# A change to a kernel

A Trainium2 kernel in Tile. Each change is traced through the code before it is run; then its result is given, and at the end why.

## The inputs

From the reference program:

~~~python
D_MODEL = 1024
BATCH = 1
SEQ = 2048
DEPTH = 1
CHUNK = 64
N_PREV_CHUNKS = 8
BAND = N_PREV_CHUNKS + 1
D_MIX = D_MODEL
HEAD_DIM = 64
ATTN_WIDTH = D_MIX // 2
N_ATTN_HEADS = ATTN_WIDTH // HEAD_DIM
CONV_WIDTH = D_MIX // 4
CONV_K = 3
POOL_WIDTH = D_MIX - ATTN_WIDTH - CONV_WIDTH
POOL_WINDOWS = (2, 4, 8, 16)
N_POOL_GROUPS = len(POOL_WINDOWS)
POOL_GROUP = POOL_WIDTH // N_POOL_GROUPS
REL_CLIP = 128
D_IN = 3 * ATTN_WIDTH + 3 * CONV_WIDTH + POOL_WIDTH
D_FF = 4 * D_MODEL
EPS = 1e-6
NEG_INF = -1e30
kernel_name = "hybrid_chunked_attn_conv_pool_trunk"
_drawn_inputs = setup_inputs
def setup_inputs(seed: int = 0) -> dict:
    key = jax.random.key(seed)
    ks = jax.random.split(key, 13)
    f32 = jnp.float32
    L = DEPTH
    x = jax.random.normal(ks[0], (BATCH, SEQ, D_MODEL), f32)
    norm1_g = 1.0 + 0.05 * jax.random.normal(ks[1], (L, D_MODEL), f32)
    w_in = jax.random.normal(ks[2], (L, D_MODEL, D_IN), f32) * D_MODEL ** -0.5
    q_norm_g = 1.0 + 0.05 * jax.random.normal(ks[3], (L, HEAD_DIM), f32)
    k_norm_g = 1.0 + 0.05 * jax.random.normal(ks[4], (L, HEAD_DIM), f32)
    rel_bias = 0.1 * jax.random.normal(ks[5], (L, N_ATTN_HEADS, 2 * REL_CLIP + 1), f32)
    conv_w = jax.random.normal(ks[6], (L, CONV_K, CONV_WIDTH), f32) * CONV_K ** -0.5
    pool_w = jax.random.normal(ks[7], (L, N_POOL_GROUPS, POOL_GROUP, POOL_GROUP), f32) * POOL_GROUP ** -0.5
    pool_scale = 0.5 + 0.1 * jax.random.normal(ks[8], (L, POOL_WIDTH), f32)
    w_out = jax.random.normal(ks[9], (L, D_MIX, D_MODEL), f32) * D_MIX ** -0.5
    norm2_g = 1.0 + 0.05 * jax.random.normal(ks[10], (L, D_MODEL), f32)
    w_mlp1 = jax.random.normal(ks[11], (L, D_MODEL, D_FF), f32) * D_MODEL ** -0.5
    w_mlp2 = jax.random.normal(ks[12], (L, D_FF, D_MODEL), f32) * D_FF ** -0.5
    return {"x": x, "norm1_g": norm1_g, "w_in": w_in, "q_norm_g": q_norm_g,
            "k_norm_g": k_norm_g, "rel_bias": rel_bias, "conv_w": conv_w,
            "pool_w": pool_w, "pool_scale": pool_scale, "w_out": w_out,
            "norm2_g": norm2_g, "w_mlp1": w_mlp1, "w_mlp2": w_mlp2}
def setup_inputs(seed=0):
    import zlib
    import numpy as np
    out = dict(_drawn_inputs(seed))
    spreads = {}
    factors = {'q_norm_g': 8.0, 'k_norm_g': 8.0, 'rel_bias': 8.0}
    for name, (base, spread) in spreads.items():
        noise = np.random.default_rng([zlib.crc32(name.encode()), seed]).standard_normal(out[name].shape)
        drawn = base * np.exp(spread * noise) if base else spread * noise
        out[name] = __import__('jax').numpy.asarray(drawn.astype(out[name].dtype))
    for name, factor in factors.items():
        out[name] = (out[name] * factor).astype(out[name].dtype)
    return out
~~~

## The kernel

This version passes the check below. Parts that the changes do not touch are left out, as marked.

~~~python
from contextlib import ExitStack
import concourse.bass as bass
import concourse.tile as tile
from concourse import mybir
from concourse.masks import make_identity
from concourse._compat import with_exitstack
F32 = mybir.dt.float32
F32R = mybir.dt.float32r
F16 = mybir.dt.float16
BF16 = mybir.dt.bfloat16
AF = mybir.ActivationFunctionType
ALU = mybir.AluOpType
AX = mybir.AxisListType
PSUM = bass.MemoryType.PSUM
DRAM = bass.MemoryType.DRAM
P = 128
D = 1024
S = 2048
H = 8
HD = 64
FF = 4096
EPS = 1e-6
NEG = -1e30
TB = 512
NB = S // TB
NT = TB // P
KT = D // P
TM = 1024
PSC = 16384.0
WOPS, RAWS, TMPS = 12, 7, 7
C_G1, C_G2, C_QG, C_KG, C_CW, C_PS, C_FB = 0, 8, 16, 17, 18, 24, 26
NCOL = 34
RATE, RATE0 = 0.95, 0.45
AHEAD = 1500
GAP = 0.0
CPW = lambda gp, ve, g, half: {"hi": gp.tensor_copy}
OPW = lambda gp, ve, g, half: {}
AHEADW = 2
TK, TY = 't', 't'
ORDERED = ("PE",)
LEAD = 2
EARLY = (0, 3, 5, 6)
WIN = (2, 4, 8, 16)
SPILLS = (6, 10, 14, 18)
WORDER = ("a11", "s2", "s3", "s1", "a12", "a22", "s4")
def follow(tc, ins, earlier):
    tc.add_manual_dep(ins, earlier, mybir.DependencyInfo(mybir.DependencyClass.NoSync, mybir.DependencyReason.DATA), reason="order")
class InOrder:
    def __init__(self, tc):
        nc = tc.nc
        self.tc, self.last = tc, {}
        self.engines = [{"PE": nc.tensor, "ACT": nc.scalar, "DVE": nc.vector, "POOL": nc.gpsimd}[e].engine for e in ORDERED]
        self.seen = len(nc.cur_bb.bb.instructions)
    def mark(self):
        new = self.tc.nc.cur_bb.bb.instructions[self.seen :]
        self.seen += len(new)
        for ins in new:
            if ins.engine in self.engines:
                if ins.engine in self.last:
                    follow(self.tc, ins, self.last[ins.engine])
                self.last[ins.engine] = ins.name
# ... lines 62 to 74 left out
    for _ in side:
        order.mark()
@with_exitstack
def trunk(ctx, tc, xT, cols, cinv, w_qkv, w_cp, w_out, w1, w2, nbias, pool_w, outT):
    nc = tc.nc
    sc, ve, te, gp, sy = nc.scalar, nc.vector, nc.tensor, nc.gpsimd, nc.sync
    const = ctx.enter_context(tc.tile_pool(name="const", bufs=1))
    dram = ctx.enter_context(tc.tile_pool(name="dram", bufs=1, space=DRAM))
    sm = ctx.enter_context(tc.tile_pool(name="sm", bufs=2))
    low, high = ExitStack(), ExitStack()
    psd = low.enter_context(tc.tile_pool(name="psd", bufs=2, space=PSUM))
    psa = high.enter_context(tc.tile_pool(name="psa", bufs=1, space=PSUM, side="right"))
    wraw = low.enter_context(tc.tile_pool(name="wraw", bufs=3))
    wsp = low.enter_context(tc.tile_pool(name="wsp", bufs=4))
    po = low.enter_context(tc.tile_pool(name="po", bufs=1))
    p1 = high.enter_context(tc.tile_pool(name="p1", bufs=1, side="right"))
    scr = high.enter_context(tc.tile_pool(name="scr", bufs=3, side="right"))
    hd = high.enter_context(tc.tile_pool(name="hd", bufs=2, side="right"))
    def pd(name, tag="d"):
        if tag == "d":
            return psd.tile([P, 512], F32, tag="d", name=name)
        return psa.tile([P, 512], F32, tag=tag, bufs=3 if tag == "t" else 1, name=name)
    def pbig(name, tag):
        return psa.tile([P, 2, 512], F32, tag=tag, bufs=1, name=name)
    ident = const.tile([P, P], F32, name="ident")
    make_identity(nc, ident)
    col = const.tile([P, NCOL], F32, name="col")
    sy.dma_start(col, cols)
    cin = const.tile([P, 2, 16], F32, name="cin")
    sy.dma_start(cin, cinv)
    ones = const.tile([P, 1], F32, name="ones")
    ve.memset(ones, 1.0)
    ones16 = const.tile([P, 1], BF16, name="ones16")
    ve.memset(ones16, 1.0)
    qgs = const.tile([P, 1], F32, name="qgs")
    ve.scalar_tensor_tensor(out=qgs, in0=col[:, C_QG : C_QG + 1], scalar=0.125, in1=col[:, C_KG : C_KG + 1], op0=ALU.mult, op1=ALU.mult)
    x2d = dram.tile([KT, P, S], F32, name="x2d")
    r2d = dram.tile([NB, P, TB], F32, name="r2d")
    bd = dram.tile([H, P, 640], F32, name="bd")
    kd = dram.tile([H, P, S], F32, name="kd")
    vd = dram.tile([2, H, P, NT * 2 * HD], F16, name="vd")
    def load_w(src, name, shape, hi=None, lo=None):
        raw = wraw.tile([P, 512], F32, tag="raw", name="r" + name)
        sy.dma_start(raw, src)
        w = wsp.tile([P, 2, 512], F32R, tag="w", name=name)
        (hi or sc.copy)(w[:, 0], raw)
        (lo or ve).tensor_tensor(out=w[:, 1], in0=raw, in1=w[:, 0].bitcast(F32), op=ALU.subtract)
        return w.rearrange("p s (a b) -> p s a b", a=shape)
    class Ahead:
        def __init__(self, loads):
            self.loads, self.ready = iter(loads), []
        def next(self):
            while len(self.ready) <= AHEADW:
                f = next(self.loads, None)
                if f is None:
                    break
                self.ready.append(f())
            return self.ready.pop(0)
    def mm3(out, ah, al, bh, bl, start, stop):
        te.matmul(out, ah, bh, start=start, stop=False)
        te.matmul(out, ah, bl, start=False, stop=False)
        te.matmul(out, al, bh, start=False, stop=stop)
    def rsqrt(pool, a, n, tag):
        s = pool.tile([P, n], F32, tag=tag + "s", name=tag + "s")
        sc.activation(s, a, AF.Sqrt)
        r = pool.tile([P, n], F32, tag=tag + "r", name=tag + "r")
        ve.reciprocal(r, s)
        t = pool.tile([P, n], F32, tag=tag + "t", name=tag + "t")
        ve.tensor_tensor(out=t, in0=r, in1=r, op=ALU.mult)
        ve.tensor_tensor(out=t, in0=t, in1=a, op=ALU.mult)
        ve.tensor_scalar(t, t, -0.5, 1.5, op0=ALU.mult, op1=ALU.add)
        ve.tensor_tensor(out=r, in0=r, in1=t, op=ALU.mult)
        return r
    def scratch(name):
        return scr.tile([P, 512], F32, tag="s", name=name)
    pw = p1.tile([P, 2, 2, P], F32R, name="pw")
# ... lines 151 to 154 left out
    ve.tensor_tensor(out=pw[:, 1], in0=pwv, in1=pw[:, 0].bitcast(F32), op=ALU.subtract)
    z = p1.tile([P, 2, 2 + TB], F32, name="z")
    uh = p1.tile([P, 2, 16 + TB], F32, name="uh")
    ve.memset(z[:, :, 0:2], 0.0)
    ve.memset(uh[:, :, 0:16], 0.0)
    def bias_tables():
        for h in range(H):
            t = hd.tile([P, 640], F32, tag="bias", bufs=2, name=f"bi{h}")
            ve.memset(t[:, :384], 0.0)
            ve.memset(t[64:128, 0:64], NEG)
            nb = scratch(f"nb{h}")
            sy.dma_start(nb[:, :256], nbias[h])
            ve.tensor_scalar(t[:, 384:640], nb[:, :256], col[:, C_FB + h : C_FB + h + 1], None, op0=ALU.subtract)
            ve.memset(t[0:64, 576:640], NEG)
            sy.dma_start(bd[h], t)
    def sumsq(acc, src, first, pool):
        if first:
            sc.activation(acc, src, AF.Square)
        else:
            q = pool.tile([P, TB + 16], F32, tag="win", bufs=2, name="sq")[:, :TB] if pool is scr else pool.tile([P, 512], F32, tag="sq", bufs=1, name="sq")
            sc.activation(q, src, AF.Square)
            gp.tensor_tensor(out=acc, in0=acc, in1=q, op=ALU.add)
    def token_cols(acc, name):
        t = pd(name)
        for i in range(NT):
            te.matmul(t[:, i : i + 1], acc[:, i * P : (i + 1) * P], ones, start=True, stop=True)
        c = sm.tile([P, NT], F32, tag="ms", name=name + "c")
        ve.tensor_scalar(c, t[:, :NT], 1.0 / D, EPS, op0=ALU.mult, op1=ALU.add)
        return c
    def row_bcast(cs, name):
        t = pd(name)
        for i in range(NT):
            te.matmul(t[:, i * P : (i + 1) * P], cs[:, i : i + 1].broadcast_to([P, P]), ident, start=True, stop=True)
        return t
    vsc = const.tile([P, 2], F32, name="vsc")
    vacc = p1.tile([P, 512], F32, name="vacc")
    def power_above(p):
        big = const.tile(list(p.shape), F32, name=f"big{p.shape[1]}")
        r = const.tile(list(p.shape), F32, name=f"pow{p.shape[1]}")
        ve.tensor_scalar(big, p, 16777216.0, None, op0=ALU.mult)
        ve.tensor_tensor(out=r, in0=big, in1=p, op=ALU.add)
        ve.tensor_tensor(out=r, in0=r, in1=big, op=ALU.subtract)
        ve.tensor_tensor(out=r, in0=r, in1=p, op=ALU.max)
        ve.reciprocal(big, r)
        return r, big
    def value_norms(k):
        raw = scr.tile([P, 512], F32, tag="x", bufs=5, name=f"vw{k}")
        sy.dma_start(raw, w_qkv[2, k])
        g = col[:, C_G1 + k : C_G1 + k + 1]
        q = vacc if k == 0 else scr.tile([P, TB + 16], F32, tag="win", bufs=2, name=f"vq{k}")[:, :TB]
        sc.activation(q, raw, AF.Square, scale=g)
        if k:
            gp.tensor_tensor(out=vacc, in0=vacc, in1=q, op=ALU.add)
    def value_scale():
        t = pd("vn")
        te.matmul(t, ones.broadcast_to([P, P]), vacc, start=True, stop=True)
        m = const.tile([P, 1], F32, name="vm")
        ve.tensor_reduce(out=m, in_=t, axis=AX.X, op=ALU.max)
        ve.tensor_scalar(m, m, 1.05, 1e-30, op0=ALU.mult, op1=ALU.max)
        sc.activation(m, m, AF.Sqrt)
        r, inv = power_above(m)
        ve.tensor_scalar(vsc[:, 0:1], inv, 1024.0, None, op0=ALU.mult)
        ve.tensor_scalar(vsc[:, 1:2], r, 1.0 / (1024.0 * PSC), None, op0=ALU.mult)
    cn = const.tile([P, FF // P], F32, name="cn")
    sq2 = const.tile([P, 64], F32, name="sq2")
    exps = []
    def paced(square):
        if exps:
            follow(tc, square.ins, exps[-1].ins.name)
    def survey():
        def norms(f0, group):
            t = pd(f"cn{f0}")
            for i in range(8):
                te.matmul(t[:, i : i + 1], group[:, i], ones16, start=True, stop=True)
            ve.tensor_copy(cn[:, f0 : f0 + 8], t[:, 0:8])
        full = None
        for ft in range(FF // P):
            if ft % 8 == 0:
                group = scr.tile([P, 8, P], BF16, tag="pg", bufs=2, name=f"pg{ft}")
            qs = []
            for half in range(2):
                raw = scr.tile([P, 512], F32, tag="x", bufs=5, name=f"pr{ft}_{half}")
                sy.dma_start(raw, w1[ft, half])
                q = scr.tile([P, 4, P], BF16, tag="pq", bufs=3, name=f"pq{ft}_{half}")
                paced(sc.activation(q.rearrange("p a b -> p (a b)"), raw, AF.Square))
                qs.append(q)
            q = qs[0]
            gp.tensor_tensor(out=q, in0=q, in1=qs[1], op=ALU.add)
            gp.tensor_tensor(out=q[:, :2], in0=q[:, :2], in1=q[:, 2:], op=ALU.add)
            gp.tensor_tensor(out=group[:, ft % 8], in0=q[:, 0], in1=q[:, 1], op=ALU.add)
            if ft % 8 == 2 and full:
                norms(*full)
            if ft % 8 == 7:
                full = (ft - 7, group)
            yield
        yield
        norms(*full)
        for i in range(64):
            raw = scr.tile([P, 512], F32, tag="x", bufs=5, name=f"ps{i}")
            sy.dma_start(raw, w2[i // 16, (i // 2) % 8, i % 2])
            q = scr.tile([P, 512], BF16, tag="pq", bufs=3, name=f"pt{i}")
            paced(sc.activation(q, raw, AF.Square, accum_out=sq2[:, i : i + 1]))
            if i % 2:
                yield
    surveyed = survey()
    g2s = const.tile([P, KT], F32, name="g2s")
    gpow = const.tile([P, 1], F32, name="gpow")
    sw = const.tile([P, 2], F32, name="sw")
    beta = const.tile([P, 1], F32, name="beta")
    def gain_scale():
        m = const.tile([P, 1], F32, name="mg")
        gg = const.tile([P, KT], F32, name="ggs")
        g = col[:, C_G2 : C_G2 + KT]
        ve.tensor_tensor(out=gg, in0=g, in1=g, op=ALU.mult)
        ve.tensor_reduce(out=m, in_=gg, axis=AX.X, op=ALU.max)
        t = pd("mg")
        te.matmul(t[:, :P], m.broadcast_to([P, P]), ident, start=True, stop=True)
        ve.tensor_reduce(out=m, in_=t[:, :P], axis=AX.X, op=ALU.max)
# ... lines 273 to 276 left out
        ve.tensor_scalar(g2s, g, inv, 256.0, op0=ALU.mult, op1=ALU.mult)
    def scales():
        for _ in surveyed:
            pass
        m = const.tile([P, 4], F32, name="m")
        ve.tensor_reduce(out=m[:, 0:1], in_=cn, axis=AX.X, op=ALU.max)
        ve.tensor_reduce(out=m[:, 1:2], in_=sq2, axis=AX.X, op=ALU.max)
        t = pd("mx")
        for i in range(2):
            te.matmul(t[:, i * P : (i + 1) * P], m[:, i : i + 1].broadcast_to([P, P]), ident, start=True, stop=True)
        ve.tensor_reduce(out=m[:, 0:2], in_=t[:, : 2 * P].rearrange("p (i q) -> p i q", i=2), axis=AX.X, op=ALU.max)
        ve.tensor_scalar(m[:, 0:2], m[:, 0:2], 1.05, 1e-30, op0=ALU.mult, op1=ALU.max)
        p = const.tile([P, 2], F32, name="p")
        sc.activation(p, m[:, 0:2], AF.Sqrt)
        p, big = power_above(p)
        ve.tensor_scalar(sw, big, 8192.0, None, op0=ALU.mult)
        ve.tensor_tensor(out=m[:, 3:4], in0=p[:, 0:1], in1=gpow, op=ALU.mult)
        ve.tensor_tensor(out=m[:, 3:4], in0=m[:, 3:4], in1=m[:, 3:4], op=ALU.mult)
        ve.tensor_scalar(m[:, 3:4], m[:, 3:4], 2.0**-17, None, op0=ALU.mult)
        ve.tensor_tensor(out=beta, in0=m[:, 3:4], in1=p[:, 1:2], op=ALU.mult)
    xd = dram.tile([2, 4, 7, P, 1024], F16, name="xd")
    OPS = ("b11", "t2", "t3", "t1", "b21", "t4", "b22")
    def early_operands():
        for k in range(4):
            q = {}
            for n in range(2):
                rr = scr.tile([P, 512], F32, tag="x", bufs=5, name=f"er{k}_{n}")
                sy.dma_start(rr, r2d[n])
                for half in range(2):
                    kk = k + 4 * half
                    t = scr.tile([P, 512], F32, tag="x", bufs=5, name=f"e{k}_{half}{n}")
                    sy.dma_start(t, x2d[kk, :, n * 512 : n * 512 + 512])
                    ve.scalar_tensor_tensor(out=t, in0=t, scalar=g2s[:, kk : kk + 1], in1=rr, op0=ALU.mult, op1=ALU.mult)
                    q[half, n] = t
                    yield
            def put(src, op):
                t = scr.tile([P, 2, 512], F16, tag="pg", bufs=2, name=f"e{op}_{k}")
                sc.copy(t[:, 0], src)
                ve.tensor_tensor(out=t[:, 1], in0=src, in1=t[:, 0], op=ALU.subtract)
                sy.dma_start(xd[0, k, OPS.index(op)], t.rearrange("p a b -> p (a b)"))
            b11, b12, b21, b22 = q[0, 0], q[0, 1], q[1, 0], q[1, 1]
            put(b11, "b11")
            gp.tensor_tensor(out=b11, in0=b12, in1=b11, op=ALU.subtract)
            gp.tensor_tensor(out=b12, in0=b22, in1=b12, op=ALU.subtract)
            yield
            put(b21, "b21")
            put(b22, "b22")
            gp.tensor_tensor(out=b22, in0=b22, in1=b11, op=ALU.subtract)
            yield
            put(b11, "t1")
            put(b12, "t3")
            gp.tensor_tensor(out=b21, in0=b21, in1=b22, op=ALU.subtract)
            yield
            put(b22, "t2")
            put(b21, "t4")
            yield
    def block(b, prev_out):
        t0 = b * TB
        xgs = [p1.tile([P, 2, TB], F32R, tag="xg", bufs=KT, name=f"xg{b}_{k}") for k in range(KT)]
        acc = p1.tile([P, TB], F32, tag="acc", name=f"acc{b}")
        def load_x(k):
            xr = scr.tile([P, 512], F32, tag="x", bufs=5, name=f"x{b}_{k}")
            sy.dma_start(xr, xT[k * P : (k + 1) * P, t0 : t0 + TB])
            g = col[:, C_G1 + k : C_G1 + k + 1]
            xg = xgs[k]
            sc.activation(xg[:, 0], xr, AF.Copy, scale=g)
            ve.scalar_tensor_tensor(out=xg[:, 1], in0=xr, scalar=g, in1=xg[:, 0].bitcast(F32), op0=ALU.mult, op1=ALU.subtract)
            sumsq(acc, xr, k == 0, scr)
        nrm = {}
        v = p1.tile([P, H, NT, 2, HD], F16, tag="v", name=f"v{b}")
        def project(c, also=lambda k: None):
            if c != 1:
                big = pbig(f"a{b}_{c}", "s")
                ac = [big[:, 0], big[:, 1]] + [pd(f"a{b}_{c}_{i}", "t") for i in range(2)]
            else:
                ac = [pd(f"a{b}_{c}_{i}", "dydt"[i]) for i in range(4)]
            for k in range(KT):
                if c == 0:
                    load_x(k)
                w = load_w(w_qkv[c, k], f"wq{b}_{c}_{k}", 1)
                if b == 0 and c == 1:
                    value_norms(k)
                for i in range(NT):
                    mm3(ac[i], xgs[k][:, 0, i * P : (i + 1) * P], xgs[k][:, 1, i * P : (i + 1) * P], w[:, 0, 0], w[:, 1, 0], k == 0, k == KT - 1)
                also(k)
            return ac
        acq = project(0)
        ms1 = token_cols(acc, f"ms1_{b}")
        rstd = rsqrt(sm, ms1, NT, "r1")
        epsq = sm.tile([P, NT], F32, tag="epsq", name=f"epsq{b}")
        ve.tensor_scalar(epsq, ms1, EPS, None, op0=ALU.mult)
        def normalize(ac, nm):
            ss = sm.tile([P, NT, H], F32, tag="ss", name=f"ss{nm}{b}")
            for i in range(NT):
                q = scratch(f"sq{nm}{b}_{i}")
                sc.activation(q, ac[i], AF.Square)
                ve.tensor_reduce(out=ss[:, i], in_=q.rearrange("p (h d) -> p h d", h=H), axis=AX.X, op=ALU.add)
                ve.tensor_scalar(ss[:, i], ss[:, i], 1.0 / HD, epsq[:, i : i + 1], op0=ALU.mult, op1=ALU.add)
            f = rsqrt(sm, ss.rearrange("p t h -> p (t h)"), NT * H, "rq")
            o = p1.tile([P, NT, TB], F32, tag="n" + nm, name=f"n{nm}{b}")
            for i in range(NT):
                ve.tensor_tensor(
                    out=o[:, i].rearrange("p (h d) -> p h d", h=H),
                    in0=ac[i].rearrange("p (h d) -> p h d", h=H),
                    in1=f[:, i * H : (i + 1) * H].unsqueeze(2).broadcast_to([P, H, HD]),
                    op=ALU.mult,
                )
            return o
        def prep(hp):
            nat = {}
            for nm in "kq":
# ... lines 388 to 390 left out
                hi = hd.tile([P, TB], F32R, tag="nat", bufs=3, name=f"{nm}hi{b}_{hp}")
                lo = hd.tile([P, TB], F32R, tag="nat", bufs=3, name=f"{nm}lo{b}_{hp}")
# ... lines 393 to 405 left out
            for j in range(2):
# ... lines 407 to 409 left out
                kx = hd.tile([P, 2 * TB], F32R, tag="kx", bufs=2, name=f"kx{b}_{h}")
                first = 0 if b else TB
                sy.dma_start(kx[:, first:].bitcast(F32), kd[h, :, t0 - TB + first : t0 + TB])
                qs = hd.tile([P, TB], F32R, tag="qs", bufs=2, name=f"qs{b}_{h}")
                qx = hd.tile([P, TB], F32R, tag="qx", bufs=2, name=f"qx{b}_{h}")
# ... lines 415 to 418 left out
                if b:
                    vp = hd.tile([P, NT, 2, HD], F16, tag="vp", bufs=2, name=f"vp{b}_{h}")
                    sy.dma_start(vp.rearrange("p t s d -> p (t s d)"), vd[(b - 1) % 2, h])
                bi = hd.tile([P, 640], F32, tag="bias", bufs=2, name=f"b{b}_{h}")
# ... lines 423 to 428 left out
        nrm["q"] = normalize(acq, "q")
# ... lines 430 to 433 left out
        def early():
            nrm["k"] = normalize(ack, "k")
            yield
            first.extend((yield from prep(0)))
            yield
        steps = early()
        acv = project(2, lambda k: next(steps) if k in EARLY else None)
        R = p1.tile([P, TB], F32, tag="acc", name=f"R{b}")
        vr = sm.tile([P, NT], F32, tag="vr", name=f"vr{b}")
        ve.tensor_scalar(vr, rstd, vsc[:, 0:1], None, op0=ALU.mult)
        for i in range(NT):
            src = acv[i].rearrange("p (h d) -> p h d", h=H)
            sc.activation(v[:, :, i, 0], src, AF.Copy, scale=vr[:, i : i + 1])
            ve.scalar_tensor_tensor(out=v[:, :, i, 1], in0=src, scalar=vr[:, i : i + 1], in1=v[:, :, i, 0], op0=ALU.mult, op1=ALU.subtract)
        if b < NB - 1:
            for h in range(H):
                sy.dma_start(vd[b % 2, h], v[:, h].rearrange("p t s d -> p (t s d)"))
        rb = row_bcast(rstd, f"rb{b}")
        sc.copy(R, rb)
        mix = po.tile([P, 2, KT, TB], F32R, tag="mix", name=f"mix{b}")
        def scores(u, st):
            hp, j, i = u
            h = 2 * hp + j
            kx, qs, qx, vp, bi = st["heads"][j]
            lo_t = max(0, 4 * b + i - 4) - (4 * b - 4)
            nk = (4 + i + 1 - lo_t) * P
            ne = 1 if nk <= 512 else 2
            hk = nk // ne
            c0 = lo_t * P
            s = pbig(f"s{b}_{h}_{i}", "s")
            for e in range(ne):
                ks = slice(c0 + e * hk, c0 + (e + 1) * hk)
                te.matmul(s[:, e, :hk], qs[:, i * P : (i + 1) * P], kx[:, ks], start=True, stop=False)
                te.matmul(s[:, e, :hk], qx[:, i * P : (i + 1) * P], kx[:, ks], start=False, stop=True)
            sb = hd.tile([P, 640], F32, tag="sb", bufs=2, name=f"sb{b}_{h}_{i}")
            nmx = sm.tile([P, 1], F32, tag="nmx", bufs=4, name=f"nm{b}_{h}_{i}")
            ve.tensor_tensor_reduce(
                out=sb[:, :nk].rearrange("p (e k) -> p e k", e=ne),
                in0=s[:, :ne, :hk],
                in1=bi[:, 640 - nk :].rearrange("p (e k) -> p e k", e=ne),
                scale=-1.0, scalar=3.0e38, op0=ALU.add, op1=ALU.min, accum_out=nmx,
            )
            exps.append(sc.activation(sb[:, :nk], sb[:, :nk], AF.Exp, bias=nmx, scale=-1.0, accum_out=st["l"][:, i, j : j + 1]))
            return sb, lo_t, nk, vp
        def flip(u, st, sb, lo_t, nk, vp):
            hp, j, i = u
            h = 2 * hp + j
            pp = hd.tile([P, 2, 640], F16, tag="pp", name=f"pp{b}_{h}_{i}")
            for c0, c1 in ((0, nk),) if nk <= 512 else ((0, 384), (384, nk)):
                pt = pd(f"pt{b}_{h}_{i}_{c0}", "t")
                n = c1 - c0
                for m in range(n // P):
                    te.transpose(pt[:, m * P : (m + 1) * P], sb[:, c0 + m * P : c0 + (m + 1) * P], ident)
                sc.activation(pp[:, 0, c0:c1], pt[:, :n], AF.Copy, scale=PSC)
                ve.scalar_tensor_tensor(out=pp[:, 1, c0:c1], in0=pt[:, :n], scalar=PSC, in1=pp[:, 0, c0:c1], op0=ALU.mult, op1=ALU.subtract)
            return u, st, pp, lo_t, nk // P, vp
        def values(u, st, pp, lo_t, nkt, vp):
            hp, j, i = u
            h = 2 * hp + j
            if j == 0 and i == 0:
                st["y"] = pd(f"y{b}_{hp}", "y").rearrange("p (t h d) -> p t h d", t=NT, h=2)
            for m in range(nkt):
                a = lo_t + m
                vv = vp[:, a] if a < 4 else v[:, h, a - 4]
                ms_ = slice(m * P, (m + 1) * P)
                for r, (pi, vi) in enumerate(((0, 0), (0, 1), (1, 0))):
                    te.matmul(st["y"][:, i, j], pp[:, pi, ms_], vv[:, vi], start=(m == 0 and r == 0), stop=(m == nkt - 1 and r == 2))
            if j == 1 and i == NT - 1:
                rl = sm.tile([P, NT, 2], F32, tag="rl", name=f"rl{b}_{hp}")
                ve.reciprocal(rl, st["l"])
                ve.tensor_scalar(rl, rl, vsc[:, 1:2], None, op0=ALU.mult)
                yn = hd.tile([P, NT, 2, HD], F32, tag="yn", bufs=1, name=f"yn{b}_{hp}")
                ve.tensor_tensor(out=yn, in0=st["y"], in1=rl.unsqueeze(3).broadcast_to([P, NT, 2, HD]), op=ALU.mult)
                return hp, yn
        def finish(hp, yn):
            yt = pd(f"yt{b}_{hp}", TY)
            for i in range(NT):
                te.transpose(yt[:, i * P : (i + 1) * P], yn[:, i].rearrange("p h d -> p (h d)"), ident)
            sc.copy(mix[:, 0, hp], yt)
            ve.tensor_tensor(out=mix[:, 1, hp], in0=yt, in1=mix[:, 0, hp].bitcast(F32), op=ALU.subtract)
        def attention(first):
# ... lines 515 to 518 left out
            for u in units + [None, None]:
                if u:
                    hp, j, i = u
                    if j == 0 and i == 0:
                        st = {"heads": ready}
                        st["l"] = sm.tile([P, NT, 2], F32, tag="l", name=f"l{b}_{hp}")
# ... lines 525 to 549 left out
        def dense(g):
            t = pd(f"cp{b}_{g}")
            for half in range(2):
                w = weights.next()
                for kk in range(4):
                    k = half * 4 + kk
                    mm3(t, w[:, 0, kk], w[:, 1, kk], xgs[k][:, 0], xgs[k][:, 1], k == 0, k == KT - 1)
                    if kk % 2 and k < KT - 1:
                        yield
            return t
        def split(e, src):
            sc.copy(mix[:, 0, e], src)
            ve.tensor_tensor(out=mix[:, 1, e], in0=src, in1=mix[:, 0, e].bitcast(F32), op=ALU.subtract)
        def convpool():
            def windows(j):
# ... lines 565 to 569 left out
                for lev in range(levels):
                    o = scr.tile([P, n], F32, tag="win", bufs=2, name=f"w{b}_{j}_{lev}")
# ... lines 572 to 576 left out
                mh = scr.tile([P, 2, TB], F32R, tag="mh", bufs=1, name=f"mh{b}_{j}")
# ... lines 578 to 588 left out
            def mapped(j, mh):
                t = pd(f"pl{b}_{j}")
                mm3(t, pw[:, 0, j], pw[:, 1, j], mh[:, 0], mh[:, 1], True, True)
                g = col[:, C_PS + j : C_PS + j + 1]
                sc.activation(mix[:, 0, 6 + j], t, AF.Copy, scale=g)
                ve.scalar_tensor_tensor(out=mix[:, 1, 6 + j], in0=t, scalar=g, in1=mix[:, 0, 6 + j].bitcast(F32), op0=ALU.mult, op1=ALU.subtract)
# ... lines 595 to 632 left out
        acc2 = po.tile([P, TB], F32, tag="acc2", name=f"acc2{b}")
# ... lines 634 to 637 left out
        def outproj(weights):
            ts = {}
            for d, half in halves:
# ... lines 641 to 649 left out
                if half == 0:
                    xr = po.tile([P, 512], F32, tag="xo", bufs=2, name=f"xo{b}_{d}")
# ... lines 652 to 656 left out
        def stats():
            for _ in range(3):
                yield
            ms2 = token_cols(acc2, f"ms2_{b}")
            for _ in range(4):
                yield
            r2 = rsqrt(sm, ms2, NT, "r1")
            rb2 = row_bcast(r2, f"rb2{b}")
            r2s = po.tile([P, 512], F32, tag="sq", bufs=1, name=f"r2s{b}")
            sc.copy(r2s, rb2)
            sy.dma_start(r2d[b], r2s)
            yield
        def pace(steps):
            for n, _ in enumerate(steps):
                if n % 5 < 2:
                    next(surveyed, None)
                yield
# ... lines 674 to 677 left out
        def side():
            yield from prev_outproj(weights)
            c = convpool()
            for _ in prev_stats():
                next(c)
                yield
            ahead = early_operands() if b == NB - 1 else iter(())
            for _ in c:
                next(ahead, None)
                yield
            for _ in ahead:
                yield
# ... lines 690 to 696 left out
    pm0 = ctx.enter_context(tc.tile_pool(name="pm0", bufs=2, space=PSUM, side="right"))
    xp = ctx.enter_context(tc.tile_pool(name="xp", bufs=28, side="right"))
    wp = ctx.enter_context(tc.tile_pool(name="wp", bufs=WOPS, side="right"))
    rp = ctx.enter_context(tc.tile_pool(name="rp", bufs=RAWS, side="right"))
    sp = ctx.enter_context(tc.tile_pool(name="sp", bufs=TMPS, side="right"))
    def tmp(name):
        return sp.tile([P, 512], F32, tag="t", name=name)
    def split16(src, pool, tag, name, scale=None):
        t = pool.tile([P, 2, 512], F16, tag=tag, name=name)
        if scale is None:
            sc.copy(t[:, 0], src)
            ve.tensor_tensor(out=t[:, 1], in0=src, in1=t[:, 0], op=ALU.subtract)
        else:
            sc.activation(t[:, 0], src, AF.Copy, scale=scale)
            ve.scalar_tensor_tensor(out=t[:, 1], in0=src, scalar=scale, in1=t[:, 0], op0=ALU.mult, op1=ALU.subtract)
        return t
    def weight_sums(srcs, scale, nm):
        raws = []
        for i, src in enumerate(srcs):
            t = rp.tile([P, 512], F32, tag="r", name=f"r{i}_{nm}")
# ... lines 717 to 719 left out
        s1 = rp.tile([P, 512], F32, tag="r", name=f"s1_{nm}")
        mk = lambda src, op: split16(src, wp, "w", f"{op}_{nm}", scale)
        o = {}
        gp.tensor_tensor(out=s1, in0=a21, in1=a22, op=ALU.add)
        o["a11"] = mk(a11, "a11")
        gp.tensor_tensor(out=a21, in0=a11, in1=a21, op=ALU.subtract)
        o["a12"] = mk(a12, "a12")
        o["s1"] = mk(s1, "s1")
        gp.tensor_tensor(out=s1, in0=s1, in1=a11, op=ALU.subtract)
        o["a22"] = mk(a22, "a22")
        o["s3"] = mk(a21, "s3")
        gp.tensor_tensor(out=a12, in0=a12, in1=s1, op=ALU.subtract)
# ... lines 732 to 738 left out
        gp.tensor_tensor(out=t1, in0=b12, in1=b11, op=ALU.subtract)
        gp.tensor_tensor(out=b12, in0=b22, in1=b12, op=ALU.subtract)
        o["b21"] = mk(b21, "b21")
        o["b22"] = mk(b22, "b22")
        gp.tensor_tensor(out=b22, in0=b22, in1=t1, op=ALU.subtract)
        o["t1"] = mk(t1, "t1")
        o["t3"] = mk(b12, "t3")
        gp.tensor_tensor(out=b21, in0=b21, in1=b22, op=ALU.subtract)
# ... lines 747 to 749 left out
    def product(bank, w, xs, start):
        n = len(xs)
        for q in range(n):
            for i, (a, c) in enumerate(((0, 0), (0, 1), (1, 0))):
                te.matmul(bank, w[:, a, q * P : (q + 1) * P], xs[q][:, c], start=start and q == 0 and i == 0, stop=q == n - 1 and i == 2, skip_group_check=not start)
    def prepare(tb, k, mk):
        rr = []
# ... lines 757 to 761 left out
        for kk in (k, k + 4):
            for n in range(2):
                t0 = tb * TM + n * 512
                t = rp.tile([P, 512], F32, tag="r", name=f"x2_{tb}_{kk}_{n}")
# ... lines 766 to 769 left out
    def prepare_spill(tb, k):
        def mk(src, op):
            t = split16(src, wp, "w", f"y{op}_{tb}_{k}")
            sy.dma_start(xd[tb, k, OPS.index(op)], t.rearrange("p a b -> p (a b)"))
        prepare(tb, k, mk)
    def reload_steps(tb, out):
        for i, op in enumerate(OPS):
            for k in range(4):
                t = xp.tile([P, 2, 512], F16, tag="x", name=f"z{op}_{tb}_{k}")
                sy.dma_start(t.rearrange("p a b -> p (a b)"), xd[tb, k, i])
                out[k][op] = t
            yield
    def reload(tb):
        out = [{} for _ in range(4)]
        for _ in reload_steps(tb, out):
            pass
        return out
    NC = 4
    NU = FF // 256 // NC
    wd = dram.tile([2, NC, 4, len(WORDER), P, 1024], F16, name="wd")
    def load(u):
# ... lines 791 to 793 left out
        if tb:
            o = {}
            for n, op in enumerate(WORDER):
                o[op] = wp.tile([P, 2, 512], F16, tag="w", name=f"{op}_{nm}")
# ... lines 798 to 808 left out
    X = [{} for _ in range(4)]
    steps = reload_steps(0, X)
    for n, _ in enumerate(prev_out[1](Ahead(prev_out[0]))):
# ... lines 812 to 815 left out
    for _ in steps:
        pass
    for _ in prev_out[2]():
        pass
    low.close()
    pm1 = ctx.enter_context(tc.tile_pool(name="pm1", bufs=2, space=PSUM))
    ap = ctx.enter_context(tc.tile_pool(name="ap", bufs=1))
    fp = ctx.enter_context(tc.tile_pool(name="fp", bufs=28))
    def bank(i, nm):
        return (pm1 if i == 3 else pm0).tile([P, 512], F32, tag=f"b{i}", name=f"b{i}_{nm}")
    def up(u, w, X):
# ... lines 827 to 833 left out
        ve.tensor_tensor(out=u2, in0=b[1], in1=u2, op=ALU.add)
        product(b[2], w["s3"], xs("t3"), True)
        u3 = tmp("u3" + nm)
        ve.tensor_tensor(out=u3, in0=b[2], in1=u2, op=ALU.add)
        product(b[3], w["s1"], xs("t1"), True)
        ve.tensor_tensor(out=u3, in0=b[3], in1=u3, op=ALU.add)
# ... lines 840 to 842 left out
        ve.tensor_tensor(out=c21, in0=b[2], in1=u2, op=ALU.add)
        product(b[3], w["s4"], xs("b22"), False)
        ve.tensor_tensor(out=u2, in0=b[3], in1=u2, op=ALU.add)
        c11 = tmp("c11" + nm)
        for src, dst in ((b[0], c11), (u3, u3), (c21, c21), (u2, u2)):
            sc.activation(dst, src, AF.Relu, scale=2.0**-19)
            sc.activation(dst, dst, AF.Square)
        return data_sums(c11, u2, c21, u3, lambda src, op: split16(src, fp, "f", f"f{op}_{nm}"), nm)
    def down(u, w, F, acc):
        _, tb, c, dp = u
        nm = "_".join(map(str, u))
# ... lines 854 to 856 left out
        def add(a, bk, fresh=False):
            if fresh and c == 0:
                sc.copy(a, bk)
            else:
                ve.tensor_tensor(out=a, in0=a, in1=bk, op=ALU.add)
# ... lines 862 to 887 left out
    for n, u in enumerate(units):
# ... lines 889 to 894 left out
        if kind == "u":
            if i == 0:
                F = []
                if c == 0:
                    acc = ap.tile([P, 5, 4, 512], F32, tag="acc", name=f"acc{tb}")
# ... lines 900 to 902 left out
        else:
            down(u, w, F, acc)
            if c == NC - 1 and i == 3 and tb == 0:
                X = Xn
def kernel(**inputs):
# ... lines 908 to 919 left out
    def pack_cols(w, ncol):
        k, n = w.shape
        return np.ascontiguousarray(w.reshape(k // 512, 4, 128, n // 128, 128).transpose(3, 0, 2, 1, 4)).reshape(n // 128, k // 512, 128, 512)
    w_cp = np.stack([pack_cols(np.ascontiguousarray(g), 1)[0] for g in groups])
    w_qkv = np.ascontiguousarray(w_in[:, :1536].reshape(8, 128, 3, 512).transpose(2, 0, 1, 3))
    w_out = pack_cols(a["w_out"][0], 1)
    w1 = pack_cols(a["w_mlp1"][0], 1)
    w2 = np.ascontiguousarray(a["w_mlp2"][0].reshape(4, 4, 2, 128, 8, 128).transpose(0, 4, 2, 3, 1, 5)).reshape(4, 8, 2, 128, 512)
    cols = np.zeros((128, NCOL), f32)
    cols[:, C_G1 : C_G1 + 8] = a["norm1_g"][0].reshape(8, 128).T
    cols[:, C_G2 : C_G2 + 8] = a["norm2_g"][0].reshape(8, 128).T
    cols[:, C_QG] = np.tile(a["q_norm_g"][0], 2)
    cols[:, C_KG] = np.tile(a["k_norm_g"][0], 2)
# ... lines 933 to 937 left out
    rb = a["rel_bias"][0]
# ... lines 939 to 941 left out
    nbias = np.ascontiguousarray(rb[:, np.clip(dist, -128, 128) + 128])
# ... lines 943 to 946 left out
    cinv = np.zeros((128, 2, 16), f32)
    for g in range(4):
        cinv[64 * (g % 2) : 64 * (g % 2) + 64, g // 2] = f32(1) / np.minimum(np.arange(16) + 1, WIN[g]).astype(f32)
    arrays = {
        "xT": np.ascontiguousarray(a["x"][0].T),
        "cols": cols,
        "cinv": cinv,
        "w_qkv": w_qkv,
        "w_cp": w_cp,
        "w_out": w_out,
        "w1": w1,
        "w2": w2,
        "nbias": nbias,
        "pool_w": pw.reshape(128, 256),
    }
    nc = bacc.Bacc("TRN2", target_bir_lowering=False, num_devices=1)
    args = {n: nc.dram_tensor(n, v.shape, mybir.dt.from_np(v.dtype), kind="ExternalInput").ap() for n, v in arrays.items()}
    args["outT"] = nc.dram_tensor("outT", (D, S), F32, kind="ExternalOutput").ap()
# ... lines 965 to 969 left out
~~~

## The check

Each version is built for the chip and then run in the instruction-level simulator with its race detector on. The run must end, and the outputs must be finite and agree with the reference within bounds. A version can fail by a data race, a semaphore race, a deadlock, NaN or inf, wrong values, a read of memory that it has not written, or a refusal by the build. The simulator fills memory that was never written with NaN and refuses most reads of bytes that still belong to an earlier tile. Tile gives a tile its slot at its first write; tiles of one tag take their slots in the order in which the code first writes them, while other ready work may be reordered; a deadlock over slots is found when the kernel is built. The race detector takes semaphore waits and drains, with what follows from them, as order. Queue order serves between TensorE's matmuls and transposes, except in the row-tile case below; on another engine it does not order a compute instruction's write after an earlier compute instruction's read, whatever the distance. It also counts as data races, when nothing orders them, two engines on one PSUM bank and 32-partition quadrant, reads included; two matmuls from different row tiles of one tiling mode into one bank and quadrant; and two Pool instructions in which different Q7 cores both read or both write the same 16 partitions, the cores being counted from each operand's start partition. A wait on an engine's compute instruction covers its earlier compute instructions. Most reads of SBUF or PSUM bytes last written under another tensor's name are refused, padding included.

## Change 1, to the kernel above

~~~diff
--- before.py
+++ after.py
@@ -75,7 +75,7 @@
     for _ in side:
         order.mark()
 @with_exitstack
-def trunk(ctx, tc, xT, cols, cinv, w_qkv, w_cp, w_out, w1, w2, nbias, pool_w, outT):
+def trunk(ctx, tc, xT, xN, cols, cinv, w_qkv, w_cp, w_out, w1, w1t, w2, nbias, pool_w, outT):
     nc = tc.nc
     sc, ve, te, gp, sy = nc.scalar, nc.vector, nc.tensor, nc.gpsimd, nc.sync
     const = ctx.enter_context(tc.tile_pool(name="const", bufs=1))
@@ -104,8 +104,6 @@
     sy.dma_start(cin, cinv)
     ones = const.tile([P, 1], F32, name="ones")
     ve.memset(ones, 1.0)
-    ones16 = const.tile([P, 1], BF16, name="ones16")
-    ve.memset(ones16, 1.0)
     qgs = const.tile([P, 1], F32, name="qgs")
     ve.scalar_tensor_tensor(out=qgs, in0=col[:, C_QG : C_QG + 1], scalar=0.125, in1=col[:, C_KG : C_KG + 1], op0=ALU.mult, op1=ALU.mult)
     x2d = dram.tile([KT, P, S], F32, name="x2d")
@@ -171,7 +169,7 @@
         if first:
             sc.activation(acc, src, AF.Square)
         else:
-            q = pool.tile([P, TB + 16], F32, tag="win", bufs=2, name="sq")[:, :TB] if pool is scr else pool.tile([P, 512], F32, tag="sq", bufs=1, name="sq")
+            q = pool.tile([P, 512], F32, tag="sq", bufs=1, name="sq")
             sc.activation(q, src, AF.Square)
             gp.tensor_tensor(out=acc, in0=acc, in1=q, op=ALU.add)
     def token_cols(acc, name):
@@ -187,7 +185,7 @@
             te.matmul(t[:, i * P : (i + 1) * P], cs[:, i : i + 1].broadcast_to([P, P]), ident, start=True, stop=True)
         return t
     vsc = const.tile([P, 2], F32, name="vsc")
-    vacc = p1.tile([P, 512], F32, name="vacc")
+    vacc = p1.tile([P, 512], F32, tag="acc", name="vacc")
     def power_above(p):
         big = const.tile(list(p.shape), F32, name=f"big{p.shape[1]}")
         r = const.tile(list(p.shape), F32, name=f"pow{p.shape[1]}")
@@ -198,7 +196,7 @@
         ve.reciprocal(big, r)
         return r, big
     def value_norms(k):
-        raw = scr.tile([P, 512], F32, tag="x", bufs=5, name=f"vw{k}")
+        raw = scr.tile([P, 512], F32, tag="x", bufs=3, name=f"vw{k}")
         sy.dma_start(raw, w_qkv[2, k])
         g = col[:, C_G1 + k : C_G1 + k + 1]
         q = vacc if k == 0 else scr.tile([P, TB + 16], F32, tag="win", bufs=2, name=f"vq{k}")[:, :TB]
@@ -215,47 +213,29 @@
         r, inv = power_above(m)
         ve.tensor_scalar(vsc[:, 0:1], inv, 1024.0, None, op0=ALU.mult)
         ve.tensor_scalar(vsc[:, 1:2], r, 1.0 / (1024.0 * PSC), None, op0=ALU.mult)
-    cn = const.tile([P, FF // P], F32, name="cn")
+    sq1 = const.tile([P, 64], F32, name="sq1")
     sq2 = const.tile([P, 64], F32, name="sq2")
     exps = []
     def paced(square):
         if exps:
             follow(tc, square.ins, exps[-1].ins.name)
     def survey():
-        def norms(f0, group):
-            t = pd(f"cn{f0}")
-            for i in range(8):
-                te.matmul(t[:, i : i + 1], group[:, i], ones16, start=True, stop=True)
-            ve.tensor_copy(cn[:, f0 : f0 + 8], t[:, 0:8])
-        full = None
-        for ft in range(FF // P):
-            if ft % 8 == 0:
-                group = scr.tile([P, 8, P], BF16, tag="pg", bufs=2, name=f"pg{ft}")
-            qs = []
-            for half in range(2):
-                raw = scr.tile([P, 512], F32, tag="x", bufs=5, name=f"pr{ft}_{half}")
-                sy.dma_start(raw, w1[ft, half])
-                q = scr.tile([P, 4, P], BF16, tag="pq", bufs=3, name=f"pq{ft}_{half}")
-                paced(sc.activation(q.rearrange("p a b -> p (a b)"), raw, AF.Square))
-                qs.append(q)
-            q = qs[0]
-            gp.tensor_tensor(out=q, in0=q, in1=qs[1], op=ALU.add)
-            gp.tensor_tensor(out=q[:, :2], in0=q[:, :2], in1=q[:, 2:], op=ALU.add)
-            gp.tensor_tensor(out=group[:, ft % 8], in0=q[:, 0], in1=q[:, 1], op=ALU.add)
-            if ft % 8 == 2 and full:
-                norms(*full)
-            if ft % 8 == 7:
-                full = (ft - 7, group)
-            yield
-        yield
-        norms(*full)
-        for i in range(64):
-            raw = scr.tile([P, 512], F32, tag="x", bufs=5, name=f"ps{i}")
-            sy.dma_start(raw, w2[i // 16, (i // 2) % 8, i % 2])
-            q = scr.tile([P, 512], BF16, tag="pq", bufs=3, name=f"pt{i}")
-            paced(sc.activation(q, raw, AF.Square, accum_out=sq2[:, i : i + 1]))
+        srcs = [w1t[i // 2, i % 2] for i in range(64)] + [w2[i // 16, (i // 2) % 8, i % 2] for i in range(64)]
+        held = []
+        def look():
+            i, raw = held.pop(0)
+            acc = (sq1, sq2)[i // 64][:, i % 64 : i % 64 + 1]
+            paced(sc.activation(raw, raw, AF.Square, accum_out=acc))
+        for i, src in enumerate(srcs):
+            raw = scr.tile([P, 512], F32, tag="sv", bufs=4, name=f"{'prt'[2 * (i // 64)]}{i}")
+            sy.dma_start(raw, src)
+            held.append((i, raw))
             if i % 2:
+                while len(held) > 2:
+                    look()
                 yield
+        while held:
+            look()
     surveyed = survey()
     g2s = const.tile([P, KT], F32, name="g2s")
     gpow = const.tile([P, 1], F32, name="gpow")
@@ -279,6 +259,8 @@
         for _ in surveyed:
             pass
         m = const.tile([P, 4], F32, name="m")
+        cn = sm.tile([P, FF // P], F32, tag="ss", name="cn")
+        ve.tensor_reduce(out=cn, in_=sq1.rearrange("p (f t) -> p f t", t=2), axis=AX.X, op=ALU.add)
         ve.tensor_reduce(out=m[:, 0:1], in_=cn, axis=AX.X, op=ALU.max)
         ve.tensor_reduce(out=m[:, 1:2], in_=sq2, axis=AX.X, op=ALU.max)
         t = pd("mx")
@@ -297,20 +279,26 @@
     xd = dram.tile([2, 4, 7, P, 1024], F16, name="xd")
     OPS = ("b11", "t2", "t3", "t1", "b21", "t4", "b22")
     def early_operands():
+        rr = []
+        for n in range(2):
+            t = scr.tile([P, 512], F32, tag="x", bufs=3, name=f"er{n}")
+            sy.dma_start(t, r2d[n])
+            rr.append(t)
         for k in range(4):
-            q = {}
-            for n in range(2):
-                rr = scr.tile([P, 512], F32, tag="x", bufs=5, name=f"er{k}_{n}")
-                sy.dma_start(rr, r2d[n])
-                for half in range(2):
-                    kk = k + 4 * half
-                    t = scr.tile([P, 512], F32, tag="x", bufs=5, name=f"e{k}_{half}{n}")
-                    sy.dma_start(t, x2d[kk, :, n * 512 : n * 512 + 512])
-                    ve.scalar_tensor_tensor(out=t, in0=t, scalar=g2s[:, kk : kk + 1], in1=rr, op0=ALU.mult, op1=ALU.mult)
+            raw, q = {}, {}
+            for half in range(2):
+                for n in range(2):
+                    raw[half, n] = scr.tile([P, 512], F32, tag="sv", bufs=4, name=f"e{k}_{half}{n}")
+                    sy.dma_start(raw[half, n], x2d[k + 4 * half, :, n * 512 : n * 512 + 512])
+            yield
+            for half in range(2):
+                for n in range(2):
+                    kk, t = k + 4 * half, raw[half, n]
+                    ve.scalar_tensor_tensor(out=t, in0=t, scalar=g2s[:, kk : kk + 1], in1=rr[n], op0=ALU.mult, op1=ALU.mult)
                     q[half, n] = t
-                    yield
+                yield
             def put(src, op):
-                t = scr.tile([P, 2, 512], F16, tag="pg", bufs=2, name=f"e{op}_{k}")
+                t = scr.tile([P, 2, 512], F16, tag="pg", bufs=1, name=f"e{op}_{k}")
                 sc.copy(t[:, 0], src)
                 ve.tensor_tensor(out=t[:, 1], in0=src, in1=t[:, 0], op=ALU.subtract)
                 sy.dma_start(xd[0, k, OPS.index(op)], t.rearrange("p a b -> p (a b)"))
@@ -333,15 +321,20 @@
     def block(b, prev_out):
         t0 = b * TB
         xgs = [p1.tile([P, 2, TB], F32R, tag="xg", bufs=KT, name=f"xg{b}_{k}") for k in range(KT)]
-        acc = p1.tile([P, TB], F32, tag="acc", name=f"acc{b}")
         def load_x(k):
-            xr = scr.tile([P, 512], F32, tag="x", bufs=5, name=f"x{b}_{k}")
+            xr = scr.tile([P, 512], F32, tag="x", bufs=3, name=f"x{b}_{k}")
             sy.dma_start(xr, xT[k * P : (k + 1) * P, t0 : t0 + TB])
             g = col[:, C_G1 + k : C_G1 + k + 1]
             xg = xgs[k]
             sc.activation(xg[:, 0], xr, AF.Copy, scale=g)
             ve.scalar_tensor_tensor(out=xg[:, 1], in0=xr, scalar=g, in1=xg[:, 0].bitcast(F32), op0=ALU.mult, op1=ALU.subtract)
-            sumsq(acc, xr, k == 0, scr)
+        sx = sm.tile([P, NT, 2], F32, tag="sx", name=f"sx{b}")
+        def row_power(n):
+            raw = scr.tile([P, 512], F32, tag="sv", bufs=4, name=f"xn{b}_{n}")
+            sy.dma_start(raw, xN[4 * b + n // 2, n % 2])
+            return n, raw
+        def look_rows(n, raw):
+            sc.activation(raw, raw, AF.Square, accum_out=sx[:, n // 2, n % 2 : n % 2 + 1])
         nrm = {}
         v = p1.tile([P, H, NT, 2, HD], F16, tag="v", name=f"v{b}")
         def project(c, also=lambda k: None):
@@ -350,21 +343,33 @@
                 ac = [big[:, 0], big[:, 1]] + [pd(f"a{b}_{c}_{i}", "t") for i in range(2)]
             else:
                 ac = [pd(f"a{b}_{c}_{i}", "dydt"[i]) for i in range(4)]
+            rows = []
             for k in range(KT):
                 if c == 0:
                     load_x(k)
+                if c == (0 if b else 1):
+                    rows.append(row_power(k))
+                    if k > 1:
+                        look_rows(*rows.pop(0))
                 w = load_w(w_qkv[c, k], f"wq{b}_{c}_{k}", 1)
                 if b == 0 and c == 1:
                     value_norms(k)
                 for i in range(NT):
                     mm3(ac[i], xgs[k][:, 0, i * P : (i + 1) * P], xgs[k][:, 1, i * P : (i + 1) * P], w[:, 0, 0], w[:, 1, 0], k == 0, k == KT - 1)
                 also(k)
+            for r in rows:
+                look_rows(*r)
             return ac
         acq = project(0)
-        ms1 = token_cols(acc, f"ms1_{b}")
-        rstd = rsqrt(sm, ms1, NT, "r1")
-        epsq = sm.tile([P, NT], F32, tag="epsq", name=f"epsq{b}")
-        ve.tensor_scalar(epsq, ms1, EPS, None, op0=ALU.mult)
+        rstd, epsq = [], sm.tile([P, NT], F32, tag="epsq", name=f"epsq{b}")
+        def row_stats():
+            ms1 = sm.tile([P, NT], F32, tag="ms", name=f"ms1_{b}")
+            ve.tensor_reduce(out=ms1, in_=sx, axis=AX.X, op=ALU.add)
+            ve.tensor_scalar(ms1, ms1, 1.0 / D, EPS, op0=ALU.mult, op1=ALU.add)
+            ve.tensor_scalar(epsq, ms1, EPS, None, op0=ALU.mult)
+            rstd.append(rsqrt(sm, ms1, NT, "r1"))
+        if b:
+            row_stats()
         def normalize(ac, nm):
             ss = sm.tile([P, NT, H], F32, tag="ss", name=f"ss{nm}{b}")
             for i in range(NT):
@@ -426,6 +431,8 @@
         if b == 0:
             bias_tables()
         ack = project(1)
+        if not b:
+            row_stats()
         nrm["q"] = normalize(acq, "q")
         if b == 0:
             value_scale()
@@ -440,7 +447,7 @@
         acv = project(2, lambda k: next(steps) if k in EARLY else None)
         R = p1.tile([P, TB], F32, tag="acc", name=f"R{b}")
         vr = sm.tile([P, NT], F32, tag="vr", name=f"vr{b}")
-        ve.tensor_scalar(vr, rstd, vsc[:, 0:1], None, op0=ALU.mult)
+        ve.tensor_scalar(vr, rstd[0], vsc[:, 0:1], None, op0=ALU.mult)
         for i in range(NT):
             src = acv[i].rearrange("p (h d) -> p h d", h=H)
             sc.activation(v[:, :, i, 0], src, AF.Copy, scale=vr[:, i : i + 1])
@@ -448,7 +455,7 @@
         if b < NB - 1:
             for h in range(H):
                 sy.dma_start(vd[b % 2, h], v[:, h].rearrange("p t s d -> p (t s d)"))
-        rb = row_bcast(rstd, f"rb{b}")
+        rb = row_bcast(rstd[0], f"rb{b}")
         sc.copy(R, rb)
         mix = po.tile([P, 2, KT, TB], F32R, tag="mix", name=f"mix{b}")
         def scores(u, st):
@@ -478,14 +485,12 @@
         def flip(u, st, sb, lo_t, nk, vp):
             hp, j, i = u
             h = 2 * hp + j
-            pp = hd.tile([P, 2, 640], F16, tag="pp", name=f"pp{b}_{h}_{i}")
-            for c0, c1 in ((0, nk),) if nk <= 512 else ((0, 384), (384, nk)):
-                pt = pd(f"pt{b}_{h}_{i}_{c0}", "t")
-                n = c1 - c0
-                for m in range(n // P):
-                    te.transpose(pt[:, m * P : (m + 1) * P], sb[:, c0 + m * P : c0 + (m + 1) * P], ident)
-                sc.activation(pp[:, 0, c0:c1], pt[:, :n], AF.Copy, scale=PSC)
-                ve.scalar_tensor_tensor(out=pp[:, 1, c0:c1], in0=pt[:, :n], scalar=PSC, in1=pp[:, 0, c0:c1], op0=ALU.mult, op1=ALU.subtract)
+            ph = hd.tile([P, 2, 640], F16, tag="ph", bufs=1, name=f"ph{b}_{h}_{i}")
+            sc.activation(ph[:, 0, :nk], sb[:, :nk], AF.Copy, scale=PSC)
+            ve.scalar_tensor_tensor(out=ph[:, 1, :nk], in0=sb[:, :nk], scalar=PSC, in1=ph[:, 0, :nk], op0=ALU.mult, op1=ALU.subtract)
+            pp = hd.tile([P, 2, 5, P], F16, tag="pp", bufs=2, name=f"pp{b}_{h}_{i}")
+            for part in range(2):
+                sy.dma_start_transpose(pp[:, part, : nk // P], ph[:, part, :nk])
             return u, st, pp, lo_t, nk // P, vp
         def values(u, st, pp, lo_t, nkt, vp):
             hp, j, i = u
@@ -495,9 +500,8 @@
             for m in range(nkt):
                 a = lo_t + m
                 vv = vp[:, a] if a < 4 else v[:, h, a - 4]
-                ms_ = slice(m * P, (m + 1) * P)
                 for r, (pi, vi) in enumerate(((0, 0), (0, 1), (1, 0))):
-                    te.matmul(st["y"][:, i, j], pp[:, pi, ms_], vv[:, vi], start=(m == 0 and r == 0), stop=(m == nkt - 1 and r == 2))
+                    te.matmul(st["y"][:, i, j], pp[:, pi, m], vv[:, vi], start=(m == 0 and r == 0), stop=(m == nkt - 1 and r == 2))
             if j == 1 and i == NT - 1:
                 rl = sm.tile([P, NT, 2], F32, tag="rl", name=f"rl{b}_{hp}")
                 ve.reciprocal(rl, st["l"])
@@ -948,6 +952,7 @@
     for g in range(4):
         cinv[64 * (g % 2) : 64 * (g % 2) + 64, g // 2] = f32(1) / np.minimum(np.arange(16) + 1, WIN[g]).astype(f32)
     arrays = {
+        "xN": np.ascontiguousarray(a["x"][0].reshape(16, 128, 2, 512).transpose(0, 2, 1, 3)),
         "xT": np.ascontiguousarray(a["x"][0].T),
         "cols": cols,
         "cinv": cinv,
@@ -955,6 +960,7 @@
         "w_cp": w_cp,
         "w_out": w_out,
         "w1": w1,
+        "w1t": np.ascontiguousarray(a["w_mlp1"][0].T.reshape(32, 128, 2, 512).transpose(0, 2, 1, 3)),
         "w2": w2,
         "nbias": nbias,
         "pool_w": pw.reshape(128, 256),
~~~

### Trace

1. The hunks in order:
   - Signature: adds `xN`, `w1t`. `ones16` goes.
   - `sumsq`: keeps only the `po` style `sq` tile. `vacc` joins tag `acc` of `p1`. `x` drops from 5 slots to 3.
   - `survey`: all ACT squares with `accum_out` into `sq1`/`sq2`, through the new tag `sv`, 4 slots. The `norms` matmuls and Pool adds go.
   - `scales`: `cn` moves to `sm` tag `ss`, reduced from `sq1`.
   - `early_operands`: `er0`, `er1` held in `x`, four `sv` tiles per k, `pg` with 1 slot.
   - `block`: `acc{b}` goes; `row_power`, `look_rows`, `sx`, `row_stats` come. `rstd` becomes a list.
   - `flip`: splits `sb` into `ph` and transposes by DMA into `pp`. `values` indexes `pp[:, pi, m]`.
   - Host: arrays `xN` and `w1t`.

2. Host layouts. `xN` is (16, 2, 128, 512). For b=0, n=0 the index is [0, 0]; for b=3, n=7 it is [15, 1]. Each row is a token and each half covers 512 features, so `sx[:, n // 2, n % 2]` is the square sum for token tile n//2. The reduce over the last axis gives [P, 4], then 1/D and EPS follow. This is the same layout that `token_cols` gave. `w1t[i // 2, i % 2]` runs from [0, 0] to [31, 1] on (32, 2, 128, 512). The `(f t)` view pairs columns 2f and 2f+1, so `cn[:, f]` is the norm of hidden unit 128f+p. It matches the removed matmuls without BF16 rounding. The trunk call is left out.

3. Who writes `sx` before `row_stats`? For b=0, `project(1)` loops k=0..7; the looks of n=0..5 run at k=2..7 and the last two run after the loop. `row_stats` comes after `ack = project(1)` and before `normalize(acq, "q")`, which reads `epsq`. For b>0, `project(0)` does it and `if b: row_stats()` follows. All eight columns are written. `rstd[0]` is read only after that in the printed lines; uses in left-out lines cannot be checked.

4. Does `vacc` on tag `acc` collide? The order of first writes is `vacc` (k=0 of `project(1)`), then `R0`. The last read of `vacc` is the matmul in `value_scale`, placed before `R0` is written by `sc.copy(R, rb)`. That matmul needs nothing from `R0`. Later blocks write only `R{b}`, and the old `acc{b}` claimed the slot even earlier than `R{b}` does. It closes there.

5. Can `sv` deadlock? In `survey`, i=1 leaves two held. At i=3 four are held, then two looks leave two. So two tiles stay held across a yield, perhaps across a block boundary, and their looks, traced in the next block, are tied by `paced` to the last exp of the block before. R0 and R1 take the two free slots. R2 is written in code before `look_rows(R0)`. Must it wait for a survey tile? Slots come from a free pool, and `look_rows(R0)` needs only R0's load; ACT is not in `ORDERED`. It can run, free its slot, and R2 takes it. The same holds up to R7, so no cycle forms.

6. `early_operands` needs four `sv` slots at once. If the survey still holds two, the third e tile waits for a look that follows an exp of block 3. Attention there does not read the e tiles or `xd[0]`, so the exps go on and the slots come back. Any later survey tile would wait for the e tiles, freed by the `put` copies and subtractions and the Pool subtractions. `er0` and `er1` hold two of three `x` slots, and the printed `x` users of block 3 (`load_x`) are past. `r2d[0]` and `r2d[1]` are written by the stats of blocks 0 and 1, run in blocks 1 and 2.

7. `pg` with one slot: each `put` writes both halves and its DMA reads them; the next waits for that DMA. The later subtractions in place depend on the earlier readers, which Tile tracks.

8. `flip`. `ph[:, 0, :nk]` is the F16 of 16384·exp; exp is at most about 1, so the value is within range. `ph[:, 1, :nk]` is the remainder. Both are SBUF to SBUF. With nk=128 (b=0, i=0) the transpose writes `pp[:, part, :1]`; with nk=640 it writes `[:5]`. Output [128, nk/128, 128] has element (key, m, query), which `values` uses as the stationary operand, m up to nkt-1. So only written tiles are read.

9. Is the DMA transpose legal? The Trainium skill's DMA page asks for HWDGE, an SBUF destination, 2-byte dtype, a partition count that is a multiple of 16, and 32-byte alignment. The queue is `sy`, the type F16, 128 partitions, and the part step is 1280 bytes, which is 40×32. Two transposing streams in flight together can corrupt each other, but every printed DMA transpose is issued from `sy`, so there is one stream. How the builder maps a [128, nk] source onto the 3-D output is unseen; the shape fits the blockwise reading.

10. `ph` has one slot: the next unit's copy waits for both transposes of this one, and nothing upstream of them needs the next unit. `pp` has two slots; its readers are earlier units' matmuls. The removed PE transposes only relieve PSUM tag `t`. In-place `activation(raw, raw, ...)` is elementwise over identical addresses.

11. Space. Phase one loses 4096 (`x`), 2048 (`pg`), 3072 (`pq`), 2048 (`vacc`): 11264 bytes. It gains 8192 (`sv`), 2560 (`ph`), about 128 net for `sq1` and `cn`, and 64 for `sx`. It shrinks. Phase two has xp 57344, wp 24576, rp 14336, sp 14336, ap 40960, fp 57344: 208896 bytes. Against about 212,800, about 3,900 bytes remain for `const` and `sm`. With tiles rounded to 32 bytes, `const` is about 1824 and `sm` about 1728, so 3552. It fits by about 400 bytes.

12. Weighing: no certain fault appears. The riskiest new access is the transposed read of `pp` in `values`, closed by the matching block shape and the single `sy` stream. The next is the `sv` tag, closed by `look_rows(R0)` needing only its own load. The forecast is a pass, with residual doubt over the transpose's builder rules and slot cycles.

Verdict before the run: it passes the check (chance of passing: 71 in 100).

### Result

The version passed the check.

## Why change 1 passed

A near version deadlocked:

~~~text
DeadlockException: Deadlock detected!
Tile e0_11_9652 (needed by I-9653, InstDMACopy from kernel.py::308) is waiting for a slot of tag 'x' of pool 'scr' (bufs=4); all of that tag's slots are held by e0_00_9577, e0_01_9632, e0_10_9595, er0_1_9630.
If the tiles on a line above must be live at the same time, raise bufs= for their tag or give some of them another tag.
  line 962, in kernel: with tile.TileContext(nc, schedule_with_timeline_sim=True) as tc:
~~~

From that version to this one (the hunks that bear on the fault; 15 others are left out):

~~~diff
--- before.py
+++ after.py
@@ -199,5 +197,5 @@
         return r, big
     def value_norms(k):
-        raw = scr.tile([P, 512], F32, tag="x", bufs=4, name=f"vw{k}")
+        raw = scr.tile([P, 512], F32, tag="x", bufs=3, name=f"vw{k}")
         sy.dma_start(raw, w_qkv[2, k])
         g = col[:, C_G1 + k : C_G1 + k + 1]
@@ -298,18 +280,24 @@
     OPS = ("b11", "t2", "t3", "t1", "b21", "t4", "b22")
     def early_operands():
+        rr = []
+        for n in range(2):
+            t = scr.tile([P, 512], F32, tag="x", bufs=3, name=f"er{n}")
+            sy.dma_start(t, r2d[n])
+            rr.append(t)
         for k in range(4):
-            q = {}
-            for n in range(2):
-                rr = scr.tile([P, 512], F32, tag="x", bufs=4, name=f"er{k}_{n}")
-                sy.dma_start(rr, r2d[n])
-                for half in range(2):
-                    kk = k + 4 * half
-                    t = scr.tile([P, 512], F32, tag="x", bufs=4, name=f"e{k}_{half}{n}")
-                    sy.dma_start(t, x2d[kk, :, n * 512 : n * 512 + 512])
-                    ve.scalar_tensor_tensor(out=t, in0=t, scalar=g2s[:, kk : kk + 1], in1=rr, op0=ALU.mult, op1=ALU.mult)
+            raw, q = {}, {}
+            for half in range(2):
+                for n in range(2):
+                    raw[half, n] = scr.tile([P, 512], F32, tag="sv", bufs=4, name=f"e{k}_{half}{n}")
+                    sy.dma_start(raw[half, n], x2d[k + 4 * half, :, n * 512 : n * 512 + 512])
+            yield
+            for half in range(2):
+                for n in range(2):
+                    kk, t = k + 4 * half, raw[half, n]
+                    ve.scalar_tensor_tensor(out=t, in0=t, scalar=g2s[:, kk : kk + 1], in1=rr[n], op0=ALU.mult, op1=ALU.mult)
                     q[half, n] = t
-                    yield
+                yield
             def put(src, op):
-                t = scr.tile([P, 2, 512], F16, tag="pg", bufs=2, name=f"e{op}_{k}")
+                t = scr.tile([P, 2, 512], F16, tag="pg", bufs=1, name=f"e{op}_{k}")
                 sc.copy(t[:, 0], src)
                 ve.tensor_tensor(out=t[:, 1], in0=src, in1=t[:, 0], op=ALU.subtract)
@@ -334,7 +322,6 @@
         t0 = b * TB
         xgs = [p1.tile([P, 2, TB], F32R, tag="xg", bufs=KT, name=f"xg{b}_{k}") for k in range(KT)]
-        acc = p1.tile([P, TB], F32, tag="acc", name=f"acc{b}")
         def load_x(k):
-            xr = scr.tile([P, 512], F32, tag="x", bufs=4, name=f"x{b}_{k}")
+            xr = scr.tile([P, 512], F32, tag="x", bufs=3, name=f"x{b}_{k}")
             sy.dma_start(xr, xT[k * P : (k + 1) * P, t0 : t0 + TB])
             g = col[:, C_G1 + k : C_G1 + k + 1]
~~~

The place most easily broken is `early_operands`, which must keep four operand tiles of one k alive until the `put` calls, together with the `r2d` tile still being read.

The near version took all of these from tag `x` with 4 slots. At k=0, n=1 it held `e0_00`, `e0_10`, `e0_01` and `er0_1` when `e0_11` asked for a slot. The operand tiles are released only by code after the fourth multiply. `er0_1` is needed by that very multiply, which needs `e0_11`. Five live tiles stand against four slots; the message names exactly these five. The kernel before the change had `bufs=5`, which just fits.

This version divides the set. The four tiles `raw[half, n]` use tag `sv`, `bufs=4`, and `er0` and `er1`, loaded once before the k loop, take two of the three `x` slots. At the fourth multiply every operand has its slot, and the `put` calls and Pool subtractions then free `sv` for the next k. Survey tiles share `sv`, but `look()` on a loaded tile needs no early operand, so they give their slots back.

The deciding rule comes from the message and the stated check: tiles live together under one tag must not exceed its slots, and a tile takes its slot at first write. That the shared use of `sv` is safe is argued from the code; the pass agrees.

The trace in hindsight. The forecast was right. Step 6 decided it: four `sv` tiles per k, with `er0` and `er1` in two of three `x` slots. Step 5 covered the other sharing of `sv`. Neither set out the older demand of five tiles in one tag, and step 12 ranked the transposed read of `pp` above this risk.

The recount gives 208896 bytes for the second phase's printed pools, 1824 for `const` and 1728 for `sm`, which leaves about 400 bytes.

Step 9 rested on a guess about how the builder maps the blockwise transpose. The pass settles that for the build and simulator, along with the slot doubts. Step 6 leaned on the left-out weaving for when early operands meet the survey. Chip behaviour was not run.

To carry over. When a change cuts a tag's `bufs` or moves tiles between tags, count every tile of that tag alive at the last first write of a group, including an input that the same instruction still reads, and compare with the slots.
